# A change to a kernel

A Trainium2 kernel in raw Bass for eight cores. Each change is traced through the code before it is run; then its result is given, and at the end why.

## The inputs

From the reference program:

~~~python
D_MODEL = 1024
BATCH = 4
SEQ = 4096
DEPTH = 1
HGRN_HEADS = 4
HGRN_KEY_DIM = 128
HGRN_VAL_DIM = (D_MODEL // 2) // HGRN_HEADS
HGRN_KEY_WIDTH = HGRN_HEADS * HGRN_KEY_DIM
HGRN_WIDTH = HGRN_HEADS * HGRN_VAL_DIM
CHUNK = 64
POOL_WINDOWS = (2, 4, 8, 16)
POOL_GROUPS = len(POOL_WINDOWS)
POOL_WIDTH = D_MODEL - HGRN_WIDTH
POOL_GROUP_DIM = POOL_WIDTH // POOL_GROUPS
POOL_MAX_W = max(POOL_WINDOWS)
MIX_WIDTH = HGRN_WIDTH + POOL_WIDTH
IN_WIDTH = 2 * HGRN_KEY_WIDTH + 2 * HGRN_WIDTH + POOL_WIDTH
MEM_LEN = 256
XATTN_HEADS = 4
XATTN_HEAD_DIM = D_MODEL // XATTN_HEADS
D_FF = 4 * D_MODEL
EPS = 1e-6
def setup_inputs(seed: int = 0) -> dict:
    key = jax.random.key(seed)
    ks = jax.random.split(key, 24)
    f32 = jnp.float32
    def dense(k, shape, fan_in):
        return jax.random.normal(k, shape, f32) * (fan_in ** -0.5)
    def gain(k, shape):
        return 1.0 + 0.02 * jax.random.normal(k, shape, f32)
    return {
        "x": jax.random.normal(ks[0], (BATCH, SEQ, D_MODEL), f32),
        "mem": jax.random.normal(ks[1], (BATCH, MEM_LEN, D_MODEL), f32),
        "norm_mix_g": gain(ks[2], (DEPTH, D_MODEL)),
        "w_in": dense(ks[3], (DEPTH, D_MODEL, IN_WIDTH), D_MODEL),
        "lb_logits": 0.5 * jax.random.normal(ks[4], (DEPTH + 1, HGRN_KEY_WIDTH), f32),
        "hgrn_norm_g": gain(ks[5], (DEPTH, HGRN_HEADS, HGRN_VAL_DIM)),
        "w_pool": dense(ks[6], (DEPTH, POOL_GROUPS, POOL_GROUP_DIM, POOL_GROUP_DIM), POOL_GROUP_DIM),
        "pool_scale": gain(ks[7], (DEPTH, POOL_WIDTH)),
        "w_out": dense(ks[8], (DEPTH, MIX_WIDTH, D_MODEL), MIX_WIDTH),
        "norm_x_g": gain(ks[9], (DEPTH, D_MODEL)),
        "norm_mem_g": gain(ks[10], (DEPTH, D_MODEL)),
        "w_xq": dense(ks[11], (DEPTH, D_MODEL, XATTN_HEADS, XATTN_HEAD_DIM), D_MODEL),
        "w_xk": dense(ks[12], (DEPTH, D_MODEL, XATTN_HEADS, XATTN_HEAD_DIM), D_MODEL),
        "w_xv": dense(ks[13], (DEPTH, D_MODEL, XATTN_HEADS, XATTN_HEAD_DIM), D_MODEL),
        "w_xo": dense(ks[14], (DEPTH, XATTN_HEADS, XATTN_HEAD_DIM, D_MODEL), D_MODEL),
        "norm_ffn_g": gain(ks[15], (DEPTH, D_MODEL)),
        "w_ff1": dense(ks[16], (DEPTH, D_MODEL, D_FF), D_MODEL),
        "w_ff2": dense(ks[17], (DEPTH, D_FF, D_MODEL), D_FF),
        "final_norm_g": gain(ks[18], (D_MODEL,)),
    }
~~~

## The kernel

This version passes the check below. Parts that the changes do not touch are left out, as marked.

~~~python
import contextlib
import numpy as np
import concourse.bass as bass
import concourse.mybir as mybir
from concourse.bass_utils import run_bass_kernel_spmd
F32 = mybir.dt.float32
BF16 = mybir.dt.bfloat16
AF = mybir.ActivationFunctionType
ALU = mybir.AluOpType
AX = mybir.AxisListType
D = 1024
NTOK = 2048
# ... lines 13 to 15 left out
NORMS = (["P0", "P1", "P2", "P3", "M", "m0", "m1", "m2", "m3"] + [f"X{a}" for a in range(4)]
         + [f"F{a}" for a in range(4)] + [f"Z{a}" for a in range(4)])
NI = {n: i for i, n in enumerate(NORMS)}
GAIN = {"P": G_MIX, "M": G_MEM, "m": G_MIX, "X": G_X, "F": G_FFN, "Z": G_FIN}
XT = [1, 2, 3, 0]
MSLOT = {0: 1, 1: 2, 2: 0, 3: 1}
XSLOT = {0: 3, 1: 2, 2: 0, 3: 1}
IN_P, IN_F, IN_Q, IN_G, IN_V, OUT0 = 0, 1, 2, 3, 4, 5
# ... lines 24 to 27 left out
def build_program():
    nc = bass.Bass("TRN2", target_bir_lowering=False, dynamic_dma_scratch_size=4096)
    def din(name, shape):
        return nc.dram_tensor(name, list(shape), F32, kind="ExternalInput").ap()
    x_d = din("x", [4, 128, 8, 512])
    xp_d = din("xp", [4, 128, 8, 512])
# ... lines 34 to 36 left out
    w_xq_d = din("w_xq", [2, 128, 8, 512])
    w_xk_d = din("w_xk", [2, 128, 8, 512])
    w_xv_d = din("w_xv", [2, 128, 8, 512])
    w_xo_d = din("w_xo", [2, 128, 8, 512])
# ... lines 41 to 51 left out
    a_d = nc.dram_tensor("a_spill", [128, 8192], BF16, kind="Internal").ap()
    vo_d = nc.dram_tensor("vo_spill", [128, 8192], BF16, kind="Internal").ap()
    es = contextlib.ExitStack()
    with es:
        def sb(name, shape, dt):
            return es.enter_context(nc.sbuf_tensor("sb_" + name, list(shape), dt))
        def sem(name):
            return nc.alloc_semaphore(name=name)
        wreg = sb("wreg", [128, 7, 8, 512], BF16)
        xt = sb("xt", [128, 4, 8, 512], F32)
        scr = sb("scr", [128, 23168], F32)
        ident = sb("ident", [128, 128], BF16)
        ones = sb("ones", [128, 128], BF16)
# ... lines 65 to 70 left out
        psc = sb("psc", [128, 4], F32)
# ... lines 72 to 77 left out
        def view(off, nbytes, dtype=F32, pattern=None, **kw):
            ap = scr[:, int(off * 256):int(off * 256) + nbytes // 4]
            if dtype == BF16:
                ap = ap.bitcast(BF16)
            return ap if pattern is None else ap.rearrange(pattern, **kw)
        def xview(off, nbytes, dtype=F32, pattern=None, **kw):
            ap = xt[:, 3].rearrange("p k t -> p (k t)")[:, int(off * 256):int(off * 256) + nbytes // 4]
            if dtype == BF16:
                ap = ap.bitcast(BF16)
            return ap if pattern is None else ap.rearrange(pattern, **kw)
        hT = [view(8 * i, 8192, BF16, "p (k t) -> p k t", k=8) for i in range(2)]
# ... lines 89 to 96 left out
        th = view(60.5, 8192, F32, "p (h t) -> p h t", h=4)
# ... lines 98 to 100 left out
        sq = [view(80.5 + i, 1024, BF16) for i in range(2)]
        kd = view(82.5, 2048, BF16, "p (h t) -> p h t", h=2)
        kdT = view(84.5, 2048, BF16, "p (h n k) -> p h n k", h=2, n=4)
# ... lines 104 to 107 left out
        sT = xview(8, 2048, BF16, "p (h t) -> p h t", h=2)
        osq = xview(10, 2048, BF16, "p (h t) -> p h t", h=2)
        wps = xview(10, 1024, BF16, "p (g c) -> p g c", g=4)
        sbf = xview(12, 2048, BF16, "p (h n c) -> p h n c", h=2, n=4)
        wst = xview(14, 2048, F32, "p (g c) -> p g c", g=4)
        ones512 = view(57, 1024, BF16)
        Dp = [Db[:, 0], Db[:, 1], view(86.5, 2048), view(88.5, 2048)]
        memT = xview(0, 8192, F32, "p (k m) -> p k m", k=8)
# ... lines 116 to 132 stand in the diff
        pe_f = [view(48 + 4 * i, 4096, F32, "p (h m) -> p h m", h=4) for i in range(2)]
        pn = [view(56 + 2 * i, 2048, BF16, "p (h m) -> p h m", h=4) for i in range(2)]
        hf = [view(o, 8192, BF16, "p (k t) -> p k t", k=8) for o in (16, 24, 40, 68.5)]
        uT = hT
        rtmp = [view(76.5, 2048), view(78.5, 2048), view(82.5, 2048)]
        ffw = [wreg[:, i] for i in range(7)] + [unit(32), unit(48), unit(60.5)]
# ... lines 139 to 144 stand in the diff
        def spread(ap, n, w):
            return ap.rearrange("p (c o) -> p c o", o=1).to_broadcast([128, n, w])
        psum = es.enter_context(nc.psum_tensor("psum", [128, 8, 512], F32))
        bank = [psum[:, b, :] for b in range(8)]
        bank_bf = [psum[:, b, :].bitcast(BF16) for b in range(8)]
        NB = 7
        full = [sem(f"bank_full{b}") for b in range(8)]
        x_in = [[sem(f"x_in{s}_{c}") for c in range(4)] for s in range(4)]
        w_in = [sem(f"w_in{i}") for i in range(5)]
        wo_in = [sem(f"w_out_in{i}") for i in range(2)]
        kv_in = {n: [sem(f"{n}_in{i}") for i in range(2)] for n in ("xq", "xk", "xv", "xo")}
        ff_in = [sem(f"ff_in{i}") for i in range(16)]
        c_in = [sem(f"const_in{i}") for i in range(5)]
# ... lines 158 to 164 stand in the diff
        xs_out = [sem(f"x_spilled{c}") for c in range(4)]
        y_out = [sem(f"y_out{c}") for c in range(4)]
        s_set = sem("ones_set")
# ... lines 168 to 173 stand in the diff
        s_rs = sem("norm_rs")
        s_hT = sem("hT")
        s_th = sem("tanh_f")
        s_ln = sem("log_f")
        s_scan = sem("scan")
# ... lines 179 to 189 left out
        s_kd = sem("kd")
        s_kdT = sem("kdT")
        s_va = sem("v_act")
        s_vd = sem("v_dve")
        s_sT = sem("sT")
# ... lines 195 to 205 left out
        s_wps = sem("wps")
# ... lines 207 to 209 left out
        s_kva = sem("kv_act")
        s_kvd = sem("kv_dve")
# ... lines 212 to 220 left out
        def hT_n(n, kc=7):
            return 8 * NI[n] + kc + 1
# ... lines 223 to 249 left out
        def pe_prog(pe):
# ... lines 251 to 253 left out
            def take(key, name, *read):
                i = place.get(name, 0)
                place[name] = i + 1
                b = ring[name][i % len(ring[name])]
                for s, n in emptied[b]:
                    pe.wait_ge(s, n)
                emptied[b] = list(read)
                n_full[b] += 1
                fills[key] = (b, n_full[b])
                return b
            def need_hT(n, kc=7):
                pe.wait_ge(s_hT, hT_n(n, kc))
            def sums(n, kc):
                w = 256 if n == "M" else 512
                if kc == 0 and NI[n] > 0:
# ... lines 269 to 277 stand in the diff
                    ins = pe.matmul(bank[b], w[:, kc, c0:c0 + 128], src[:, kc, :], start=(kc == 0), stop=(kc == 7))
                ins.then_inc(full[b], 1)
            def in_w(u):
                pe.wait_ge(w_in[u], 16)
                return wreg[:, u]
            def f_proj(T, h, name):
                proj(("f", T, h), name, (s_th, 4 * T + h + 1), in_w(IN_F), 128 * h, hT[T % 2])
            def v_proj(T, n, name):
                w = in_w(IN_V)
                b = take(("v", T, n), name, ((s_vd if n % 2 else s_va), 2 * T + n // 2 + 1))
                for kc in range(8):
                    ins = pe.matmul(bank[b], hT[T % 2][:, kc, 128 * n:128 * n + 128], w[:, kc, :], start=(kc == 0),
                                    stop=(kc == 7))
                ins.then_inc(full[b], 1)
# ... lines 292 to 294 left out
            def kd_T(T, p, name):
                b = take(("kdT", T, p), name, (s_kdT, 2 * T + p + 1))
                if T < 4:
                    pe.wait_ge(s_ke, 2 * T + p + 1)
                else:
                    pe.wait_ge(s_kd, 2 * (T - 4) + p + 1)
# ... lines 301 to 307 stand in the diff
                pe.wait_ge(s_kdT, 2 * T + p + 1)
                b = take(("pf", T, p), "P", (s_stp, 4 * T + 2 * p + 2))
                for hh in range(2):
                    h = 2 * p + hh
                    for n in range(4):
                        ins = pe.matmul(bank[b][:, 128 * hh:128 * hh + 128], kdT[:, hh, n, :],
                                        vtok[:, n, 128 * h:128 * h + 128], start=(n == 0), stop=(n == 3))
                ins.then_inc(full[b], 1)
            pe.wait_ge(s_set, 1)
            for kc in range(8):
                sums("P0", kc)
            for i in range(3):
# ... lines 320 to 341 stand in the diff
                for kc in range(8):
                    ins = pe.matmul(bank[b][:, 16 * g:16 * g + 16], w[:, kc, 128 * g:128 * g + 128], hT[1][:, kc, 496:512],
                                    start=(kc == 0), stop=(kc == 7))
            ins.then_inc(full[b], 1)
            need_hT("M")
            def kv_proj(nm, w, place0):
                for jp in range(4):
                    if jp % 2 == 0:
                        pe.wait_ge(kv_in[nm][jp // 2], 16)
                    b = take((nm, jp), "P", ((s_kvd if jp % 2 else s_kva), place0 + jp // 2 + 1))
                    for jj in range(2):
                        j4 = (2 * jp + jj) % 4
                        for kc in range(8):
# ... lines 355 to 392 stand in the diff
                bb = [take(("p", m, g), "G", (s_pb, 4 * m + g + 1)) for g in range(3)]
                for kc in range(8):
                    need_hT(f"m{m}", kc)
                    for g in range(3):
                        ins = pe.matmul(bank[bb[g]], w[:, kc, 128 * g:128 * g + 128], src[:, kc, :], start=(kc == 0),
                                        stop=(kc == 7))
                        if kc == 7:
                            ins.then_inc(full[bb[g]], 1)
                proj(("p", m, 3), "G", (s_pb, 4 * m + 4), w, 384, src)
            def scores(m, h, name):
# ... lines 403 to 406 left out
                for n in range(4):
                    lo = 128 * n
# ... lines 409 to 422 left out
            def chain(m, p):
# ... lines 424 to 427 left out
                for n in range(4):
                    lo = 128 * n
# ... lines 430 to 453 left out
            def out_proj(m, dc, name):
# ... lines 455 to 459 left out
                for kc in (4, 5, 6, 7, 0, 1, 2, 3):
                    if kc >= 4:
                        pe.wait_ge(s_pw, pw[m, kc - 4, "pooled"])
                        src = pooled[m % 2][:, kc - 4, :]
                    else:
                        pe.wait_ge(s_mix, 4 * m + kc + 1)
                        src = mixL[:, kc, :]
                    ins = pe.matmul(bank[b], w[:, kc, c0:c0 + 128], src, start=(kc == 4), stop=(kc == 3))
                ins.then_inc(full[b], 1)
            def body(i):
# ... lines 470 to 472 left out
                nxt = f"m{i + 1}" if i < 3 else "X0"
# ... lines 474 to 514 left out
                sums(nxt, 7)
                if back:
                    o_sums(m, 1)
                for n in range(4):
# ... lines 519 to 524 stand in the diff
            p_proj(0)
            for i in range(4):
                body(i)
            def att_scores(a, n, name):
# ... lines 529 to 531 left out
                for hp in range(2):
# ... lines 533 to 536 left out
                    ins.then_inc(full[b], 1)
            def att_T(a, n, name):
                k = 4 * a + n
                b = take(("T", a, n), name, (s_pt, k + 1))
                for j in range(8):
                    h, mc = divmod(j, 2)
# ... lines 543 to 597 left out
            for a in range(4):
                nxt = ("X2", "X3", "F0", "F1")[a]
# ... lines 600 to 633 left out
        def act_prog(a):
            def wait_full(key):
                b, n = fills[key]
                a.wait_ge(full[b], n)
                return b
            def rs(n):
                w = 256 if n == "M" else 512
                i = NI[n]
                acc = bank[NB][:, 0:w]
                a.wait_ge(s_sum, 8 * i + 8)
                a.activation(out=acc, in_=acc, func=AF.Ln, scale=1.0 / D, bias=EPS).then_inc(s_nln, 1)
                a.wait_ge(s_nln, i + 1)
                a.activation(out=acc, in_=acc, func=AF.Exp, scale=-0.5).then_inc(s_rs, 1)
# ... lines 647 to 651 left out
            def ln_f(T, p):
                for h in (2 * p, 2 * p + 1):
# ... lines 654 to 657 left out
                    else:
                        a.wait_ge(s_scan, 4 * 4)
                        if 4 * (T - 4) + h >= 2:
                            a.wait_ge(s_qe, 4 * (T - 4) + h - 1)
                    a.activation(out=Lb[:, h % 2, :], in_=th[:, h, :], func=AF.Ln, scale=lsc[h], bias=lbi[h]).then_inc(s_ln, 1)
            def copy_v(T, n):
# ... lines 664 to 668 left out
                a.copy(vtok[:, n, :], bank[b]).then_inc(s_va, 1)
            def kdT_copy(T, p):
                b = wait_full(("kdT", T, p))
                if 2 * T + p > 0:
# ... lines 673 to 686 stand in the diff
                ln_f(T, 1)
                if T:
                    kdT_copy(T - 1, 1)
                for p in range(2):
                    a.wait_ge(s_ext, 2 * T + p + 1)
                    for h in (2 * p, 2 * p + 1):
                        ins = a.activation(out=Dp[h], in_=Dp[h], func=AF.Exp, scale=-1.0, bias=pv[:, h:h + 1])
                    ins.then_inc(s_ed, 1)
                    if T:
                        a.wait_ge(s_stp, 4 * (T - 1) + 2 * p + 2)
# ... lines 697 to 702 stand in the diff
                return ap[:, 2 * jp:2 * jp + 2, :].rearrange("p j m -> p (j m)")
            for jp in (0, 2):
# ... lines 705 to 734 stand in the diff
                    h = 2 * p + hh
                    if n > 0:
                        a.wait_ge(s_st, st_n(m, h, n - 1))
                    elif m > 0:
# ... lines 739 to 741 left out
                    if n == 0 and (m or p):
                        pm, pp = (m, 0) if p else (m - 1, 1)
                        wait_full(("ob", pm, 2 * pp + hh))
                    a.copy(sbf[:, hh, n, :], Sst[:, n % 2, h, :]).then_inc(s_sbf, 1)
# ... lines 746 to 761 left out
            def exps(i, p):
# ... lines 763 to 767 left out
                a.activation(out=Df, in_=Lf, func=AF.Exp, scale=-1.0).then_inc(s_ed, 1)
# ... lines 769 to 774 left out
            def silu_g(i, h):
# ... lines 776 to 783 stand in the diff
                m = i - 1
                back = i > 0
                T = 4 + i
                nxt = f"m{i + 1}" if i < 3 else "X0"
# ... lines 788 to 824 left out
                    o_rms(m)
# ... lines 826 to 833 stand in the diff
                a.wait_ge(s_mx, k + 1)
# ... lines 835 to 841 left out
            def att_norm(at, n):
# ... lines 843 to 847 left out
                for h in range(4):
                    a.activation(out=pn[r][:, h, :], in_=pe_f[r][:, h, :], func=AF.Copy,
                                 scale=stat[:, r, 8 + h:9 + h]).then_inc(s_pn, 1)
# ... lines 851 to 924 left out
        def dve_prog(v):
            def wait_full(key):
                b, n = fills[key]
                v.wait_ge(full[b], n)
                return b
            def norm(n, src, dst, kcs=range(8)):
                w = 256 if n == "M" else 512
                v.wait_ge(s_rs, NI[n] + 1)
                for kc in kcs:
                    v.scalar_tensor_tensor(dst[:, kc, :], src[:, kc, :], gcol(n, kc), bank[NB][:, 0:w], ALU.mult,
                                           ALU.mult).then_inc(s_hT, 1)
            def copy_v(T, n):
                b = wait_full(("v", T, n))
                if T and T <= 4:
                    wait_full(("pf", T - 1, 1))
# ... lines 940 to 946 stand in the diff
            v.tensor_scalar(small[:, 4:8], small[:, 0:4], -0.25, -0.25, ALU.mult, ALU.add).then_inc(s_sm, 1)
            v.tensor_scalar(small[:, 8:12], small[:, 0:4], 0.25, 0.25, ALU.mult, ALU.add).then_inc(s_sm, 1)
            v.tensor_scalar(small[:, 12:16], small[:, 0:4], -0.25, 0.75, ALU.mult, ALU.add).then_inc(s_sm, 1)
            norm("P0", xt[:, 0], hT[0])
            v.wait_ge(s_sm, 4)
            v.wait_ge(s_set, 3)
            for T in range(4):
# ... lines 954 to 970 left out
                def steps(q):
                    for h in range(4):
# ... lines 973 to 976 left out
                        v.scalar_tensor_tensor(Sst[:, 1 - q % 2, h, :], Sst[:, q % 2, h, :], pv[:, 4 + h:5 + h],
                                               bank[b][:, 128 * (h % 2):128 * (h % 2) + 128], ALU.mult, ALU.add).then_inc(s_stp, 1)
                if T:
                    steps(T - 1)
                copy_v(T, 1)
# ... lines 982 to 1015 stand in the diff
                                ALU.mult).then_inc(s_sT, 1)
            def states(m, p):
                v.wait_ge(s_exs, 2 * (4 + m) + p + 1)
                for n in range(4):
                    for h in (2 * p, 2 * p + 1):
# ... lines 1021 to 1030 left out
                        v.scalar_tensor_tensor(Sst[:, 1 - n % 2, h, :], Sst[:, n % 2, h, :], hv[:, p, c:c + 1],
                                               bank[b][:, 128 * n:128 * n + 128], ALU.mult, ALU.add).then_inc(s_st, 1)
# ... lines 1033 to 1038 stand in the diff
                    v.wait_ge(s_osq, 4 * m + h + 1)
                    v.scalar_tensor_tensor(og[h], bank[b], gno[:, h:h + 1], gate[:, h, :], ALU.mult,
                                           ALU.mult).then_inc(s_og, 1)
            def mix(m):
# ... lines 1043 to 1045 left out
                for h in range(4):
                    b, _ = fills["os", m, h]
                    v.wait_ge(s_og, 4 * m + h + 1)
                    v.tensor_tensor(mixL[:, h, :], og[h], bank[b], ALU.mult).then_inc(s_mix, 1)
# ... lines 1050 to 1062 left out
            def extract(i, p):
                v.wait_ge(s_scan, 4 * (4 + i) + 2 * p + 2)
# ... lines 1065 to 1073 left out
            def sub(i, p):
                v.tensor_tensor(L3, D3, D3[:, :, 31:32].to_broadcast([128, 16, 64]), ALU.subtract).then_inc(s_sub, 1)
# ... lines 1076 to 1083 stand in the diff
                v.scalar_tensor_tensor(ke[:, 2 * p:2 * p + 2, :], th[:, 2 * p:2 * p + 2, :], -1.0, Db, ALU.add,
                                       ALU.mult).then_inc(s_ke, 1)
            def mult_q2(i, p):
# ... lines 1087 to 1089 left out
                v.tensor_tensor(q2[:, 2 * p:2 * p + 2, :].rearrange("p h (n j) -> p (h n) j", n=8),
                                qe[:, 2 * p:2 * p + 2, :].rearrange("p h (n j) -> p (h n) j", n=8),
                                spread(e[:, 0:16], 16, 64), ALU.mult).then_inc(s_q2, 1)
# ... lines 1093 to 1101 left out
            for i in range(4):
# ... lines 1103 to 1119 left out
                nxt = f"m{i + 1}" if i < 3 else "X0"
                src = xt[:, MSLOT[i + 1]] if i < 3 else xt[:, XSLOT[XT[0]]]
# ... lines 1122 to 1130 left out
                norm(nxt, src, hT[(i + 1) % 2], range(4, 8))
                if back:
                    mix(m)
                scan(i, 0)
# ... lines 1135 to 1140 stand in the diff
                mult_qe(i, 1)
                mult_ke(i, 0)
# ... lines 1143 to 1154 stand in the diff
                mult_qe(i, 3)
                mult_ke(i, 1)
# ... lines 1157 to 1162 stand in the diff
                wait_full(("S", a, n, 0))
                wait_full(("S", a, n, 1))
# ... lines 1165 to 1256 left out
        def pool_prog(p):
            def wait_full(key):
                b, n = fills[key]
# ... lines 1260 to 1271 stand in the diff
                        p.wait_ge(x_in[slot][kc // 2], 16 * nth)
                return ready
            def load_in(u):
                p.dma_start(out=wreg[:, u], in_=w_in_d[u]).then_inc(w_in[u], 16)
            def load_ff(i):
# ... lines 1277 to 1310 stand in the diff
                    step[0] += 1
                    ins.then_inc(s_pw, 1)
# ... lines 1313 to 1319 stand in the diff
                if m >= 2:
                    wait_full(("out", m - 2, 7))
                for g in range(4):
                    p.wait_ge(s_pb, 4 * m + g + 1)
                    p.wait_ge(s_pw, pw[m, g, "head"])
                    now, sh = pbuf[g], 1
                    for i in range(g + 1):
                        to, lo = ptmp[i % 2], 2 * sh - 1
                        p.wait_ge(s_pw, step[0])
                        done(p.tensor_tensor(to[:, lo:528], now[:, lo:528], now[:, lo - sh:528 - sh], ALU.add))
                        now, sh = to, 2 * sh
                    p.wait_ge(s_pw, pw[m, g, "sum"])
                    if m == 0:
                        p.wait_ge(c_in[4], 16)
                        done(p.tensor_tensor(now[:, 16:32], now[:, 16:32], icnt[:, g, :], ALU.mult))
                        done(p.tensor_scalar(now[:, 32:528], now[:, 32:528], 1.0 / POOL_W[g], 0.0, ALU.mult, ALU.add))
                    else:
                        done(p.tensor_scalar(now[:, 16:528], now[:, 16:528], 1.0 / POOL_W[g], 0.0, ALU.mult, ALU.add))
                    p.wait_ge(s_pw, pw[m, g, "mean"])
                    done(p.tensor_tensor(pooled[m % 2][:, g, :], now[:, 16:528], pbuf[g][:, 16:528], ALU.subtract))
                    done(p.tensor_copy(halo[:, g, :], pbuf[g][:, 512:528]))
            def kd_of(m, pr):
                p.wait_ge(s_ke, 2 * (4 + m) + pr + 1)
                p.wait_ge(s_exs, 2 * (4 + m) + pr + 1)
                T, pp = (4 + m, 0) if pr else (3 + m, 1)
                wait_full(("kdT", T, pp))
                p.tensor_tensor(kd.rearrange("p h (n j) -> p (h n) j", n=8),
                                ke[:, 2 * pr:2 * pr + 2, :].rearrange("p h (n j) -> p (h n) j", n=8),
                                spread(hv[:, pr, 16:32], 16, 64), ALU.mult).then_inc(s_kd, 1)
# ... lines 1349 to 1361 left out
            for i in range(4):
                if i:
                    kd_of(i - 1, 1)
                if i < 3:
# ... lines 1366 to 1377 stand in the diff
            squares("X1", xa(1), after_resid(1))
            squares("X2", xa(2), after_resid(2))
# ... lines 1380 to 1417 left out
        def sp_prog(s):
            def wait_full(key):
                b, n = fills[key]
                s.wait_ge(full[b], n)
# ... lines 1422 to 1430 stand in the diff
            s.wait_ge(w_in[IN_F], 16)
            load_x(xp_d, 1, 1)
            load_x(xp_d, 2, 2)
            s.wait_ge(s_hT, hT_n("P0"))
            load_x(xp_d, 3, 0)
            s.dma_start(out=memT, in_=mem_d).then_inc(m_in, 16)
            s.wait_ge(s_hT, hT_n("P1"))
# ... lines 1438 to 1450 stand in the diff
                s.dma_start(out=xs_d[:, 2 * c:2 * c + 2, :], in_=xt[:, MSLOT[0], 2 * c:2 * c + 2, :]).then_inc(xs_out[c], 16)
            for c in range(4):
# ... lines 1453 to 1460 stand in the diff
                s.dma_start(out=xt[:, 3, 2 * c:2 * c + 2, :], in_=xs_d[:, 2 * c:2 * c + 2, :]).then_inc(x_in[3][c], 16)
            for a in range(4):
                for c in range(4):
                    s.wait_ge(s_hT, hT_n(f"Z{a}", 2 * c + 1))
                    s.dma_start(out=y_d[XT[a]][:, 2 * c:2 * c + 2, :],
                                in_=xt[:, XSLOT[XT[a]], 2 * c:2 * c + 2, :]).then_inc(y_out[c], 16)
# ... lines 1467 to 1486 left out
def _constants():
    ident = np.eye(128, dtype=np.float32)
# ... lines 1489 to 1494 left out
def kernel(x, mem, norm_mix_g, w_in, lb_logits, hgrn_norm_g, w_pool, pool_scale, w_out,
# ... lines 1496 to 1529 left out
    for core in range(8):
        b, half = divmod(core, 2)
# ... lines 1532 to 1540 left out
    for core in range(8):
        b, half = divmod(core, 2)
# ... lines 1543 to 1545 left out
~~~

## The check

Each version is built for the chip and then run in the instruction-level simulator with its race detector on. The run must end, and the outputs must be finite and agree with the reference within bounds. A version can fail by a data race, a semaphore race, a deadlock, NaN or inf, wrong values, a read of memory that it has not written, or a refusal by the build. The simulator fills memory that was never written with NaN and refuses most reads of bytes that still belong to an earlier tile.

## Change 1, to the kernel above

~~~diff
--- before.py
+++ after.py
@@ -116,17 +116,19 @@
         hm = xview(8, 4096, BF16, "p (k m) -> p k m", k=8)
         kT = xview(12, 4096, BF16, "p (j m) -> p j m", j=8)
         vT = xview(0, 4096, BF16, "p (j m) -> p j m", j=8)
+        sqp = [view(32 + i, 1024, BF16) for i in range(8)]
+        kdp = [kd, view(40, 2048, BF16, "p (h t) -> p h t", h=2)]
         def unit(off):
             return view(off, 8192, BF16, "p (k c) -> p k c", k=8)
+        x0_flat = xt[:, 0].rearrange("p k t -> p (k t)").bitcast(BF16)
         xk_w = [wreg[:, 5], wreg[:, 6]]
         xv_w = [unit(16), unit(24)]
-        xq_w = [unit(32), unit(40)]
-        xo_w = [unit(48), wreg[:, IN_G]]
-        A0 = wreg[:, 5:7].rearrange("p u k c -> p (u k c)")
-        VO0 = view(16, 16384, BF16)
+        xq_w = [x0_flat[:, 4096 * i:4096 * i + 4096].rearrange("p (k c) -> p k c", k=8) for i in range(2)]
+        xo_w = [wreg[:, 5], wreg[:, 6]]
+        Ast = [xview(4 + 4 * i, 4096, BF16, "p (d c) -> p d c", d=2) for i in range(2)]
+        VO0 = x0_flat
         A1 = wreg[:, 0:2].rearrange("p u k c -> p (u k c)").rearrange("p (d c) -> p d c", d=8)
         VO1 = wreg[:, 2:4].rearrange("p u k c -> p (u k c)").rearrange("p (j c) -> p j c", j=8)
-        A0v = A0.rearrange("p (d c) -> p d c", d=8)
         VO0v = VO0.rearrange("p (j c) -> p j c", j=8)
         hq = hT
         PT = [view(60.5, 8192, BF16, "p (j t) -> p j t", j=8), view(32, 8192, BF16, "p (j t) -> p j t", j=8)]
@@ -139,6 +141,10 @@
         cq = [small[:, 4 + h:5 + h] for h in range(4)]
         lsc = [small[:, 8 + h:9 + h] for h in range(4)]
         lbi = [small[:, 12 + h:13 + h] for h in range(4)]
+        def sq_at(n, kc):
+            return sqp[kc] if NI[n] <= NI["m0"] else sq[kc % 2]
+        def sq_n(n, kc):
+            return 8 * NI[n] - 4 + kc + 1 if NI[n] else kc // 2 + 1
         def gcol(n, kc):
             c = 8 * GAIN[n[0]] + kc
             return gains[:, c:c + 1]
@@ -158,7 +164,7 @@
         cb_in = [sem(f"cst_in{i}") for i in range(3)]
         m_in = sem("mem_in")
         wp_in = sem("w_pool_in")
-        a_out = sem("a_spilled")
+        a_out = [sem(f"a_spilled{i}") for i in range(2)]
         vo_out = sem("vo_spilled")
         a_in = sem("a_back")
         vo_in = sem("vo_back")
@@ -168,6 +174,7 @@
         s_sm = sem("small_dve")
         s_sma = sem("small_act")
         s_sq = sem("sq_pool")
+        s_sq0 = sem("sq_first")
         s_sqz = sem("sq_act")
         s_sum = sem("norm_sum")
         s_nln = sem("norm_ln")
@@ -269,9 +276,11 @@
                     pe.wait_ge(s_hT, 8 * NI[n])
                 if n[0] == "Z":
                     pe.wait_ge(s_sqz, 8 * int(n[1]) + kc + 1)
+                elif n == "P0" and kc % 2:
+                    pe.wait_ge(s_sq0, kc // 2 + 1)
                 else:
-                    pe.wait_ge(s_sq, 8 * NI[n] + kc + 1)
-                pe.matmul(bank[NB][:, 0:w], ones[:], sq[kc % 2][:, 0:w], start=(kc == 0), stop=(kc == 7)).then_inc(s_sum, 1)
+                    pe.wait_ge(s_sq, sq_n(n, kc))
+                pe.matmul(bank[NB][:, 0:w], ones[:], sq_at(n, kc)[:, 0:w], start=(kc == 0), stop=(kc == 7)).then_inc(s_sum, 1)
             def proj(key, name, read, w, c0, src):
                 b = take(key, name, read)
                 for kc in range(8):
@@ -301,7 +310,7 @@
                 for hh in range(2):
                     for n in range(4):
                         lo = 512 * hh + 128 * n
-                        ins = pe.transpose(bank_bf[b][:, lo:lo + 128], kd[:, hh, 128 * n:128 * n + 128], ident[:])
+                        ins = pe.transpose(bank_bf[b][:, lo:lo + 128], (kdp[p] if T < 4 else kd)[:, hh, 128 * n:128 * n + 128], ident[:])
                 ins.then_inc(full[b], 1)
             def prefix_states(T, p):
                 need_v(T)
@@ -320,22 +329,23 @@
                 pe.wait_ge(cb_in[i], 16)
             for T in range(4):
                 need_hT(f"P{T}")
-                nxt = f"P{T + 1}" if T < 3 else "M"
                 for h in range(4):
                     f_proj(T, h, "P")
-                    sums(nxt, 2 * h)
-                    sums(nxt, 2 * h + 1)
+                    if T < 2:
+                        sums(f"P{T + 1}", 2 * h)
+                        sums(f"P{T + 1}", 2 * h + 1)
                 if T:
                     kd_T(T - 1, 0, "P")
-                v_proj(T, 0, "P")
-                v_proj(T, 1, "P")
-                if T:
-                    kd_T(T - 1, 1, "P")
-                    prefix_states(T - 1, 0)
-                v_proj(T, 2, "P")
-                if T:
-                    prefix_states(T - 1, 1)
-                v_proj(T, 3, "P")
+                for n in range(4):
+                    v_proj(T, n, "P")
+                    if T in (1, 2):
+                        sums(("P3", "M")[T - 1], 2 * n)
+                        sums(("P3", "M")[T - 1], 2 * n + 1)
+                    if T and n == 1:
+                        kd_T(T - 1, 1, "P")
+                        prefix_states(T - 1, 0)
+                    if T and n == 2:
+                        prefix_states(T - 1, 1)
             w = in_w(IN_P)
             b = take(("halo",), "P", (s_halo, 1))
             for g in range(4):
@@ -355,38 +365,39 @@
                             ins = pe.matmul(bank[b][:, 256 * jj:256 * jj + 256], w[jp // 2][:, kc, 128 * j4:128 * j4 + 128],
                                             hm[:, kc, :], start=(kc == 0), stop=(kc == 7))
                     ins.then_inc(full[b], 1)
+                    if nm == "xk":
+                        sums("m0", 2 * jp)
+                        sums("m0", 2 * jp + 1)
             kv_proj("xk", xk_w, 0)
             kd_T(3, 0, "P")
             kv_proj("xv", xv_w, 2)
             kd_T(3, 1, "P")
             prefix_states(3, 0)
             prefix_states(3, 1)
-            pe.wait_ge(s_kva, 2)
-            pe.wait_ge(s_kvd, 2)
-            for dc in range(8):
-                if dc % 4 == 0:
-                    pe.wait_ge(kv_in["xq"][dc // 4], 16)
-                for hp in range(2):
-                    b = take(("A", dc, hp), "P", ((s_kvd if hp else s_kva), 4 + dc + 1))
-                    for hh in range(2):
+            def fold_attention():
+                pe.wait_ge(s_kva, 4)
+                pe.wait_ge(s_kvd, 4)
+                for dc in range(8):
+                    if dc % 4 == 0:
+                        pe.wait_ge(kv_in["xq"][dc // 4], 16)
+                    for hp in range(2):
+                        b = take(("A", dc, hp), "P", ((s_kvd if hp else s_kva), 4 + dc + 1))
+                        for hh in range(2):
+                            for e in range(2):
+                                j = 4 * hp + 2 * hh + e
+                                ins = pe.matmul(bank[b][:, 256 * hh:256 * hh + 256],
+                                                xq_w[dc // 4][:, j, 128 * (dc % 4):128 * (dc % 4) + 128], kT[:, j, :],
+                                                start=(e == 0), stop=(e == 1))
+                        ins.then_inc(full[b], 1)
+                for half in range(2):
+                    pe.wait_ge(kv_in["xo"][half], 16)
+                    for i in range(8):
+                        h, mc = divmod(i, 2)
+                        b = take(("VO", half, i), "P", ((s_kvd if i % 2 else s_kva), 12 + 4 * half + i // 2 + 1))
                         for e in range(2):
-                            j = 4 * hp + 2 * hh + e
-                            ins = pe.matmul(bank[b][:, 256 * hh:256 * hh + 256],
-                                            xq_w[dc // 4][:, j, 128 * (dc % 4):128 * (dc % 4) + 128], kT[:, j, :],
+                            ins = pe.matmul(bank[b], vT[:, 2 * h + e, 128 * mc:128 * mc + 128], xo_w[half][:, 2 * h + e, :],
                                             start=(e == 0), stop=(e == 1))
-                    ins.then_inc(full[b], 1)
-                sums("m0", dc)
-            pe.wait_ge(s_kva, 4)
-            pe.wait_ge(s_kvd, 4)
-            for k, half in enumerate((1, 0)):
-                pe.wait_ge(kv_in["xo"][half], 16)
-                for i in range(8):
-                    h, mc = divmod(i, 2)
-                    b = take(("VO", half, i), "P", ((s_kvd if i % 2 else s_kva), 12 + 4 * k + i // 2 + 1))
-                    for e in range(2):
-                        ins = pe.matmul(bank[b], vT[:, 2 * h + e, 128 * mc:128 * mc + 128], xo_w[half][:, 2 * h + e, :],
-                                        start=(e == 0), stop=(e == 1))
-                    ins.then_inc(full[b], 1)
+                        ins.then_inc(full[b], 1)
             def p_proj(m):
                 w = in_w(IN_P)
                 src = hT[m % 2]
@@ -519,6 +530,8 @@
                     v_proj(T, n, "G")
                 if i < 3:
                     p_proj(i + 1)
+                if i == 0:
+                    fold_attention()
                 if back:
                     for dc in range(8):
                         out_proj(m, dc, "OUT")
@@ -673,14 +686,18 @@
                     pT, pp = (T, 0) if p else (T - 1, 1)
                     wait_full(("pf", pT, pp) if pT < 4 else ("st", pT - 4, 2 * pp + 1))
                 a.copy(kdT.rearrange("p h n k -> p (h n k)"), bank_bf[b]).then_inc(s_kdT, 1)
+            for kc in range(1, 8, 2):
+                a.wait_ge(x_in[0][kc // 2], 16)
+                a.activation(out=sq_at("P0", kc), in_=xt[:, 0, kc, :], func=AF.Square).then_inc(s_sq0, 1)
+            rs("P0")
             a.wait_ge(s_sm, 1)
             a.activation(out=small[:, 0:4], in_=small[:, 16:20], func=AF.Tanh, scale=0.5).then_inc(s_sma, 1)
-            rs("P0")
             a.wait_ge(s_sm, 4)
             for T in range(4):
                 for h in range(4):
                     tanh_f(T, h)
-                rs(f"P{T + 1}" if T < 3 else "M")
+                if T < 2:
+                    rs(f"P{T + 1}")
                 ln_f(T, 0)
                 if T:
                     kdT_copy(T - 1, 0)
@@ -697,6 +714,8 @@
                     a.activation(out=pv[:, 4 + 2 * p:6 + 2 * p], in_=pv[:, 2 * p:2 * p + 2], func=AF.Exp).then_inc(s_exs, 1)
                 copy_v(T, 0)
                 copy_v(T, 2)
+                if T in (1, 2):
+                    rs(("P3", "M")[T - 1])
             b = wait_full(("halo",))
             a.copy(halo[:].rearrange("p g t -> p (g t)"), bank[b][:, 0:64]).then_inc(s_halo, 1)
             def flat(ap, jp):
@@ -705,30 +724,34 @@
                 b = wait_full(("xk", jp))
                 a.copy(flat(kT, jp), bank[b]).then_inc(s_kva, 1)
             kdT_copy(3, 0)
+            rs("m0")
             for jp in (0, 2):
                 b = wait_full(("xv", jp))
                 a.copy(flat(vT, jp), bank[b]).then_inc(s_kva, 1)
             kdT_copy(3, 1)
-            for dc in range(8):
-                b = wait_full(("A", dc, 0))
-                a.activation(out=A0v[:, dc, 0:512], in_=bank[b], func=AF.Copy, scale=1.0 / 16).then_inc(s_kva, 1)
-            rs("m0")
-            for half in (1, 0):
-                for i in range(0, 8, 2):
-                    b = wait_full(("VO", half, i))
-                    a.copy(VO0v[:, i, 512 * half:512 * half + 512], bank[b]).then_inc(s_kva, 1)
-            a.wait_ge(wp_in, 16)
-            a.wait_ge(c_in[3], 16)
-            wait_full(("A", 7, 1))
-            for g in range(4):
-                a.activation(out=wps[:, g, :], in_=wst[:, g, :], func=AF.Copy, scale=psc[:, g:g + 1]).then_inc(s_wps, 1)
+            def copy_A(dcs):
+                for dc in dcs:
+                    b = wait_full(("A", dc, 0))
+                    if dc >= 4:
+                        a.wait_ge(a_out[dc // 2 % 2], 16)
+                    a.activation(out=Ast[dc // 2 % 2][:, dc % 2, 0:512], in_=bank[b], func=AF.Copy,
+                                 scale=1.0 / 16).then_inc(s_kva, 1)
+            def copy_VO():
+                for half in range(2):
+                    for i in range(0, 8, 2):
+                        b = wait_full(("VO", half, i))
+                        wait_full(("A", 7, 1))
+                        a.copy(VO0v[:, i, 512 * half:512 * half + 512], bank[b]).then_inc(s_kva, 1)
+                a.wait_ge(a_out[1], 32)
+                a.wait_ge(wp_in, 16)
+                a.wait_ge(c_in[3], 16)
+                for g in range(4):
+                    a.activation(out=wps[:, g, :], in_=wst[:, g, :], func=AF.Copy, scale=psc[:, g:g + 1]).then_inc(s_wps, 1)
             def copy_p(m):
                 for g in range(4):
                     b = wait_full(("p", m, g))
                     if m:
                         a.wait_ge(s_pw, pw[m - 1, g, "halo"])
-                    else:
-                        wait_full(("VO", 0, 7))
                     a.copy(pbuf[g][:, 16:528], bank[b]).then_inc(s_pb, 1)
             def states_bf(m, p, n):
                 for hh in range(2):
@@ -776,8 +799,6 @@
                 b = wait_full(("g", i, h))
                 if i:
                     a.wait_ge(s_og, 4 * (i - 1) + h + 1)
-                else:
-                    a.wait_ge(vo_out, 16)
                 a.activation(out=gate[:, h, :], in_=bank[b], func=AF.Silu).then_inc(s_g, 1)
             copy_p(0)
             for i in range(4):
@@ -826,8 +847,14 @@
                 if i < 3:
                     copy_p(i + 1)
                 exps(i, 0)
+                if i == 0:
+                    copy_A(range(4))
                 ln_f(T, 1)
+                if i == 0:
+                    copy_A(range(4, 8))
                 exps(i, 1)
+                if i == 0:
+                    copy_VO()
             def att_exp(at, n):
                 k = 4 * at + n
                 r = k % 2
@@ -940,7 +967,7 @@
                 elif T:
                     wait_full(("ob", T - 5, 3))
                 v.tensor_copy(vtok[:, n, :], bank[b]).then_inc(s_vd, 1)
-            for i in range(5):
+            for i in range(2):
                 v.wait_ge(c_in[i], 16)
             v.tensor_tensor(small[:, 16:20], lbl[:, 4:8], lbl[:, 0:4], ALU.subtract).then_inc(s_sm, 1)
             v.wait_ge(s_sma, 1)
@@ -982,34 +1009,45 @@
                 copy_v(T, 3)
                 for p in range(2):
                     if 2 * T + p > 0:
-                        wait_full(("kdT", T, 0) if p else ("kdT", T - 1, 1))
+                        if T:
+                            wait_full(("kdT", T - 1, p))
                     v.wait_ge(s_ed, 2 * T + p + 1)
                     for h in (2 * p, 2 * p + 1):
-                        ins = v.scalar_tensor_tensor(kd[:, h % 2, :], th[:, h, :], -1.0, Dp[h], ALU.add, ALU.mult)
+                        ins = v.scalar_tensor_tensor(kdp[p][:, h % 2, :], th[:, h, :], -1.0, Dp[h], ALU.add, ALU.mult)
                     ins.then_inc(s_ke, 1)
             def flat(ap, jp):
                 return ap[:, 2 * jp:2 * jp + 2, :].rearrange("p j m -> p (j m)")
             for jp in (1, 3):
                 b = wait_full(("xk", jp))
                 v.tensor_copy(flat(kT, jp), bank[b]).then_inc(s_kvd, 1)
+            norm("m0", xt[:, MSLOT[0]], hT[0], range(4))
             for jp in (1, 3):
                 b = wait_full(("xv", jp))
                 v.tensor_copy(flat(vT, jp), bank[b]).then_inc(s_kvd, 1)
+                if jp == 1:
+                    norm("m0", xt[:, MSLOT[0]], hT[0], range(4, 8))
             steps(3)
-            for dc in range(8):
-                b = wait_full(("A", dc, 1))
-                v.tensor_scalar(A0v[:, dc, 512:1024], bank[b], 1.0 / 16, 0.0, ALU.mult, ALU.add).then_inc(s_kvd, 1)
-            norm("m0", xt[:, MSLOT[0]], hT[0])
-            for half in (1, 0):
-                for i in range(1, 8, 2):
-                    b = wait_full(("VO", half, i))
-                    v.tensor_copy(VO0v[:, i, 512 * half:512 * half + 512], bank[b]).then_inc(s_kvd, 1)
+            def copy_A(dcs):
+                for dc in dcs:
+                    b = wait_full(("A", dc, 1))
+                    if dc >= 4:
+                        v.wait_ge(a_out[dc // 2 % 2], 16)
+                    v.tensor_scalar(Ast[dc // 2 % 2][:, dc % 2, 512:1024], bank[b], 1.0 / 16, 0.0, ALU.mult,
+                                    ALU.add).then_inc(s_kvd, 1)
+            def copy_VO():
+                for half in range(2):
+                    for i in range(1, 8, 2):
+                        b = wait_full(("VO", half, i))
+                        v.tensor_copy(VO0v[:, i, 512 * half:512 * half + 512], bank[b]).then_inc(s_kvd, 1)
             def mask_scores(m, h):
                 b = wait_full(("sc", m, h))
                 if h >= 2:
                     wait_full(("ob", m, h - 2))
                 elif m:
                     wait_full(("ob", m - 1, h + 2))
+                else:
+                    v.wait_ge(a_out[0], 32)
+                    v.wait_ge(a_out[1], 32)
                 v.tensor_tensor(sT[:, h % 2, :].rearrange("p (n t) -> p n t", n=4),
                                 bank[b].rearrange("p (n t) -> p n t", n=4),
                                 mask[:].rearrange("p (o t) -> p o t", o=1).to_broadcast([128, 4, 128]),
@@ -1033,6 +1071,7 @@
             def o_gate(m, p):
                 for h in (2 * p, 2 * p + 1):
                     b = wait_full(("ob", m, h))
+                    v.wait_ge(c_in[2], 16)
                     v.wait_ge(s_g, 4 * m + h + 1)
                     if h < 2:
                         v.wait_ge(s_ke, 2 * (4 + m) + 2)
@@ -1076,8 +1115,6 @@
             def mult_qe(i, h):
                 v.wait_ge(s_ec, 2 * i + h // 2 + 1)
                 v.wait_ge(s_q, 4 * i + h + 1)
-                if i == 0:
-                    v.wait_ge(vo_out, 16)
                 v.scalar_tensor_tensor(qe[:, h, :], qs[:, h, :], cq[h], Lb[:, h % 2, :], ALU.mult, ALU.mult).then_inc(s_qe, 1)
             def mult_ke(i, p):
                 v.wait_ge(s_ed, 2 * (4 + i) + p + 1)
@@ -1135,6 +1172,8 @@
                 scan(i, 1)
                 extract(i, 0)
                 sub(i, 0)
+                if i == 0:
+                    copy_A((0, 1))
                 r(0)
                 r(1)
                 mult_qe(i, 0)
@@ -1143,12 +1182,16 @@
                 r(2)
                 mult_q2(i, 0)
                 mult_x(i, 0)
+                if i == 0:
+                    copy_A((2, 3, 4, 5))
                 r(3)
                 scan(i, 2)
                 scan(i, 3)
                 r(4)
                 extract(i, 1)
                 sub(i, 1)
+                if i == 0:
+                    copy_A((6, 7))
                 r(5)
                 r(6)
                 mult_qe(i, 2)
@@ -1157,6 +1200,8 @@
                 r(7)
                 mult_q2(i, 1)
                 mult_x(i, 1)
+                if i == 0:
+                    copy_VO()
             def att_max(a, n):
                 k = 4 * a + n
                 b, _ = fills["S", a, n, 0]
@@ -1260,12 +1305,15 @@
                 p.wait_ge(full[b], n)
             def squares(n, src, ready):
                 w = 256 if n == "M" else 512
-                for kc in range(8):
+                for kc in range(0, 8, 1 if NI[n] else 2):
                     ready(kc)
                     i = 8 * NI[n] + kc
-                    if i >= 2:
-                        p.wait_ge(s_sum, i - 1)
-                    p.tensor_tensor(sq[kc % 2][:, 0:w], src[:, kc, :], src[:, kc, :], ALU.mult).then_inc(s_sq, 1)
+                    if NI[n] > NI["m0"]:
+                        if n != "m1" or kc >= 2:
+                            p.wait_ge(s_sum, i - 1)
+                    elif NI[n]:
+                        p.wait_ge(s_sum, i - 7)
+                    p.tensor_tensor(sq_at(n, kc)[:, 0:w], src[:, kc, :], src[:, kc, :], ALU.mult).then_inc(s_sq, 1)
             def loaded(slot, nth):
                 def ready(kc):
                     if kc % 2 == 0:
@@ -1277,34 +1325,35 @@
                 kind, q, half, to = FFW[i]
                 src = w_ff1_d if kind == "1" else w_ff2_d
                 p.dma_start(out=ffw[to], in_=src[2 * q + half]).then_inc(ff_in[i], 16)
-            load_in(IN_F)
+            def load_kv(nm, w, src):
+                for half in range(2):
+                    p.dma_start(out=w[half], in_=src[half]).then_inc(kv_in[nm][half], 16)
+            def mem_ready(kc):
+                p.wait_ge(m_in, 16)
             p.memset(ones[:], 1.0).then_inc(s_set, 1)
             p.memset(ones512, 1.0).then_inc(s_set, 1)
             p.memset(Sst[:], 0.0).then_inc(s_set, 1)
+            p.wait_ge(x_in[0][1], 16)
+            load_in(IN_F)
             p.dma_start(out=ident[:], in_=cst_d[:, 0:128]).then_inc(cb_in[0], 16)
             p.dma_start(out=mask[:], in_=cst_d[:, 128:256]).then_inc(cb_in[1], 16)
             p.dma_start(out=smask[:], in_=cst_d[:, 256:768]).then_inc(cb_in[2], 16)
             squares("P0", xt[:, 0], loaded(0, 1))
             load_in(IN_V)
             squares("P1", xt[:, 1], loaded(1, 1))
+            squares("P2", xt[:, 2], loaded(2, 1))
+            load_kv("xk", xk_w, w_xk_d)
+            squares("P3", xt[:, 0], loaded(0, 2))
+            load_kv("xv", xv_w, w_xv_d)
             load_in(IN_P)
-            for half in range(2):
-                p.dma_start(out=xk_w[half], in_=w_xk_d[half]).then_inc(kv_in["xk"][half], 16)
-            squares("P2", xt[:, 2], loaded(2, 1))
-            for half in range(2):
-                p.dma_start(out=xv_w[half], in_=w_xv_d[half]).then_inc(kv_in["xv"][half], 16)
-            squares("P3", xt[:, 0], loaded(0, 2))
-            def mem_ready(kc):
-                p.wait_ge(m_in, 16)
-            for half in range(2):
-                p.dma_start(out=xq_w[half], in_=w_xq_d[half]).then_inc(kv_in["xq"][half], 16)
             squares("M", memT, mem_ready)
-            for half in (1, 0):
-                p.dma_start(out=xo_w[half], in_=w_xo_d[half]).then_inc(kv_in["xo"][half], 16)
             load_in(IN_Q)
+            load_in(IN_G)
             squares("m0", xt[:, MSLOT[0]], loaded(MSLOT[0], 2))
-            wait_full(("VO", 1, 7))
-            load_in(IN_G)
+            p.wait_ge(s_hT, hT_n("P3"))
+            load_kv("xq", xq_w, w_xq_d)
+            wait_full(("xk", 3))
+            load_kv("xo", xo_w, w_xo_d)
             step = [0]
             def windows(m):
                 def done(ins):
@@ -1313,7 +1362,7 @@
                 for g in range(4):
                     if m == 0:
                         p.wait_ge(s_halo, 1)
-                        wait_full(("VO", 0, 7))
+                        p.wait_ge(s_scan, 16)
                     else:
                         p.wait_ge(s_pw, pw[m - 1, g, "halo"])
                     done(p.tensor_copy(pbuf[g][:, 0:16], halo[:, g, :]))
@@ -1366,12 +1415,12 @@
                     squares(f"m{i + 1}", xt[:, MSLOT[i + 1]], loaded(MSLOT[i + 1], (2, 3, 3)[i]))
                 else:
                     squares("X0", xa(0), after_resid(0))
+                windows(i)
+                kd_of(i, 0)
                 if i == 0:
-                    p.wait_ge(a_out, 16)
+                    wait_full(("VO", 1, 7))
                     for half in range(2):
                         p.dma_start(out=wreg[:, OUT0 + half], in_=w_out_d[half]).then_inc(wo_in[half], 16)
-                windows(i)
-                kd_of(i, 0)
             wait_full(("v", 7, 3))
             load_ff(0)
             kd_of(3, 1)
@@ -1422,9 +1471,9 @@
             def load_x(src, tile, slot):
                 for c in range(4):
                     s.dma_start(out=xt[:, slot, 2 * c:2 * c + 2, :], in_=src[tile][:, 2 * c:2 * c + 2, :]).then_inc(x_in[slot][c], 16)
-            load_x(xp_d, 0, 0)
             s.dma_start(out=gains[:], in_=gains_d[:, :]).then_inc(c_in[0], 16)
             s.dma_start(out=lbl[:], in_=lbl_d[:, :]).then_inc(c_in[1], 16)
+            load_x(xp_d, 0, 0)
             s.dma_start(out=gno[:], in_=gno_d[:, :]).then_inc(c_in[2], 16)
             s.dma_start(out=psc[:], in_=psc_d[:, :]).then_inc(c_in[3], 16)
             s.dma_start(out=icnt[:].rearrange("p g t -> p (g t)"), in_=icnt_d[:, :]).then_inc(c_in[4], 16)
@@ -1438,13 +1487,15 @@
             load_x(x_d, 0, MSLOT[0])
             s.wait_ge(s_hT, hT_n("P2"))
             load_x(x_d, 1, MSLOT[1])
-            s.wait_ge(s_kva, 12)
-            s.wait_ge(s_kvd, 12)
-            s.dma_start(out=a_d, in_=A0).then_inc(a_out, 16)
+            for i in range(4):
+                s.wait_ge(s_kva, 4 + 2 * i + 2)
+                s.wait_ge(s_kvd, 4 + 2 * i + 2)
+                s.dma_start(out=a_d[:, 2048 * i:2048 * i + 2048], in_=Ast[i % 2].rearrange("p d c -> p (d c)")).then_inc(a_out[i % 2], 16)
             s.dma_start(out=wst.rearrange("p g c -> p (g c)"), in_=w_pool_d).then_inc(wp_in, 16)
             s.wait_ge(s_kva, 20)
             s.wait_ge(s_kvd, 20)
             s.dma_start(out=vo_d, in_=VO0).then_inc(vo_out, 16)
+            s.wait_ge(vo_out, 16)
             load_x(x_d, 2, MSLOT[2])
             for c in range(4):
                 s.wait_ge(s_res, res_out(0, 2 * c + 1))
@@ -1453,8 +1504,11 @@
                 s.wait_ge(xs_out[c], 16)
                 s.dma_start(out=xt[:, MSLOT[3], 2 * c:2 * c + 2, :], in_=x_d[3][:, 2 * c:2 * c + 2, :]).then_inc(x_in[MSLOT[3]][c], 16)
             wait_full(("f", 7, 3))
+            s.wait_ge(a_out[0], 32)
+            s.wait_ge(a_out[1], 32)
             s.dma_start(out=wreg[:, 0:2].rearrange("p u k c -> p (u k c)"), in_=a_d).then_inc(a_in, 16)
             wait_full(("g", 3, 3))
+            s.wait_ge(vo_out, 16)
             s.dma_start(out=wreg[:, 2:4].rearrange("p u k c -> p (u k c)"), in_=vo_d).then_inc(vo_in, 16)
             wait_full(("out", 3, 7))
             for c in range(4):
~~~

### Trace

1. Hunks in order.
- Buffers: `sqp` (scr 32–40), `kdp[1]` (40–42); `xq_w` and `VO0` both become `x0_flat` (xt slot 0); `xo_w` becomes wreg 5, 6; `Ast` at xview 4–8 and 8–12; A0 is gone.
- Helpers `sq_at`, `sq_n`; `a_out` becomes two semaphores; new `s_sq0`.
- PE: `sums` waits, `kdp` in `kd_T`, sums of P3 and M moved behind `v_proj`, sums of m0 into `xk`, `fold_attention` moved into body 0.
- ACT: odd squares of P0, moved `rs` calls, `copy_A`/`copy_VO` in body 0, removed `vo_out` and VO waits.
- DVE: only `c_in[0:2]` at the start, `kdp`, split m0 norm, copies in body 0, waits on `a_out` and `c_in[2]`.
- Pool: `squares` waits, load order, `windows` wait, later w_out load.
- SP: four A chunks, `vo_out` wait, read-back waits.

2. Square counts. NI is P0=0, P3=3, M=4, m0=5, m1=6. Pool does P0 at kc 0, 2, 4, 6, so `s_sq` is 4 after P0; `sq_n` gives 1..4 there. P1 kc=0 gives 8-4+0+1=5, the fifth increment. Odd kc of P0 wait for `s_sq0` 1..4, matching ACT's four increments. Later norms add eight each.

3. Is a square slot overwritten early? For P1..m0, `p.wait_ge(s_sum, i - 7)`: P1 kc=0 waits 1, P1 kc=7 waits 8, m0 kc=7 (i=47) waits 40, each time the previous norm's sum of that kc. m1 moves to the two `sq` tiles: kc 0 and 1 find them unused, kc=2 (i=50) waits 49, the first m1 sum. m2 kc=0 (i=56) waits 55, the sum of m1 kc=6. Slots hold.

4. Bank 7 and hT with the moved sums. `sums("P3", 0)` sits after `v_proj(1, 0)` and waits `s_hT` 24, norm P2. DVE runs that norm in lines left out before `steps`; ACT's `rs("P2")` precedes `ln_f`, and its sums ran in f_proj of T=1. Does DVE need later PE work before norm P2? `steps(0)` does, but it is printed after that region. `rs("P3")` follows the last P3 sum, issued after `v_proj(1, 3)`, so norm P3 cannot overwrite hT[1] while T=1 is read. M repeats this at T=2. For m0, sums follow PE's T=2 reads of hT[0], and the Trainium skill, in "TensorE: Matmul & The Clock Gate", says matmuls complete in program order.

5. Scratch 32–42. First writer of `kdp[1]`: `scalar_tensor_tensor(kdp[p]...)`; it waits `kdT(T-1, p)` for T>0, the read of the same tile. `kd_of(0, 0)` writes kd after `kdT(3, 1)`, hence after `kdT(3, 0)`. Can Pool's `windows(0)` touch this region early? Its tile addresses are left out, but `squares("m1")` comes first and its kc=2 waits `s_sum` 49, a PE sum after every m0 sum, xv read and `kd_T(3, 1)`. `copy_p(0)` waits for p_proj(0), also later on PE. The removed VO wait protected the old xq/xo homes at 32–56, which no longer hold them; `ones512` is covered by `s_scan` 16.

6. Slot 0 of xt. xq is loaded after `hT_n("P3")`, when norm P3, the last reader of that tile, is finished. `VO0` covers exactly the same 16 KiB as both xq halves. ACT waits `("A", 7, 1)`; DVE waits for a VO bank, which PE fills after all A matmuls. SP spills it at 20/20, then `s.wait_ge(vo_out, 16)` before loading tile 2 there. That load is the third for slot 0, matching nth 3 in `(2,3,3)`.

7. Ast counts. xk and xv give 2+2=4 on each of `s_kva`, `s_kvd`. Chunk i waits 4+2i+2: 6, 8, 10, 12, meaning dc 2i+1 is done. Slot `dc // 2 % 2`: dc 0,1→0; 2,3→1; 4,5→0; 6,7→1. dc=4 waits `a_out[0]` 16. Could chunk 2 fill that count? It is issued at 10, after dc 4 and 5 passed their waits, so only chunk 0 can. The DMA page of the Trainium skill warns about two DMAs in flight sharing a semaphore; here the second cannot start before the first reached 16. Chunk i holds rows 2i, 2i+1 of the old layout, at 2048·i: equal.

8. Slot 3 neighbours. Ast[0] replaces memT's upper half and Ast[1] replaces hm; both are dead once PE's xk and xv have run. wst (14–16) overwrites kT after 12/12, when all A banks were copied. wps (10–11) waits `a_out[1]` 32. sT waits 32 on both semaphores at m=0, h<2; h≥2 waits `ob(0, h-2)`. sbf (12–14) is written by ACT after its A copies.

9. Deadlock in body 0. PE enters the fold after `p_proj(1)`. ACT reaches `copy_A(range(4))` after `copy_p(1)` and `exps(0, 0)`; DVE takes dc 0, 1 after `sub(0, 0)`, then `mult_qe`, whose `s_ec` came from those `exps`, then dc 2–5. ACT's `ln_f(4, 1)` needs `s_qe` 1 and 2, which DVE issues before dc 2. dc 4 needs chunk 0, sent at 6/6; dc 6 needs chunk 1 at 8/8. ACT reads A(7, 0) while DVE may wait in `scan(0, 2)`; that scan has its `ln_f` already, and fill 14 needs an older bank, of which DVE emptied up to A(5, 1), fill 11, and ACT A(6, 0), fill 12. Any ring of two or more banks moves. `exps(0, 1)` then waits on `extract(0, 1)`, free of VO. VO is drained at the end by both.

10. Weights. xo goes to wreg 5, 6 after `("xk", 3)`; w_out follows `("VO", 1, 7)`, and Pool's earlier `kd_of(0, 0)` needs only DVE's `mult_ke(0, 0)` and ACT's `exps`. IN_G's wreg 3 has no earlier tenant now. The PE readers of `s_wps` and `wo_in` are in lines left out; a read in body 0 before the fold would hang, but nothing printed shows one.

11. Constants. gno gains `c_in[2]`, psc and icnt have `c_in[3]` and `c_in[4]` at their readers. IN_F waits `x_in[0][1]`, which SP issues unconditionally. ACT's removed `vo_out` before gate and DVE's before qe guarded VO0 at scr 16; xv there is read by PE before the g and q projections.

12. Weighing. No printed line shows a fault. The riskiest new access is writing VO0 over xq in slot 0, closed by `wait_full(("A", 7, 1))` and PE order; next is the reuse of Ast, closed by the `a_out` waits. The remaining doubt is the unseen reader of wps and w_out. The forecast is a pass.

Verdict before the run: it passes the check (chance of passing: 77 in 100).

### Result

The version passed the check. It also gave the right result on a Trainium2 chip.

## Why change 1 passed

A near version failed with a data race:

~~~text
RaceCondition: Single-core race (core 0)
WRITE(sb_xt) without proper synchronization with prior op READ(sb_xt) that updates a_spilled1 to 32, but this WRITE only waited on a_spilled1 >= 16. The prior op is SDMA packets on HWDGE queue of SP (qSPDynamicHW) engines 0,1,2,3,4,5,6,7,8,9,10,11,12,13,14,15 (#33 on engine 0).
Prior Instruction I-12260 :  SP DMACopy out=[dt.bfloat16@a_spill_set+6144:[[8192, 128], [1, 2048]]] in=[dt.bfloat16@sb_xt_set+28672:[[32768, 128], [1, 2048]]] queue=qSPDynamicHW mode=Copy oob_is_err=True cce_op=AluOpType.bypass single_packet=False ant_dge_precooked=True  update:S[a_spilled1]+=16
[cut]
~~~

From that version to this one:

~~~diff
--- before.py
+++ after.py
@@ -743,4 +743,5 @@
                         wait_full(("A", 7, 1))
                         a.copy(VO0v[:, i, 512 * half:512 * half + 512], bank[b]).then_inc(s_kva, 1)
+                a.wait_ge(a_out[1], 32)
                 a.wait_ge(wp_in, 16)
                 a.wait_ge(c_in[3], 16)
@@ -1045,4 +1046,7 @@
                 elif m:
                     wait_full(("ob", m - 1, h + 2))
+                else:
+                    v.wait_ge(a_out[0], 32)
+                    v.wait_ge(a_out[1], 32)
                 v.tensor_tensor(sT[:, h % 2, :].rearrange("p (n t) -> p n t", n=4),
                                 bank[b].rearrange("p (n t) -> p n t", n=4),
~~~

The easiest place to break is the reuse of `Ast[1]`, KiB 8–12 of xt slot 3. Its last reader is SP's spill of chunk 3, issued at 12/12, and that DMA is still reading when the engines have finished their copies.

Two of the later tiles that lie there are `wps` (10–11), written by ACT, and `sT` (8–10), written by DVE. The copies of dc 6 and 7 waited only `a_out` at 16, which proves chunk 1 and not chunk 3. Now `a.wait_ge(a_out[1], 32)` holds `wps`. For m = 0, h < 2, `v.wait_ge(a_out[1], 32)` holds `sT`; h ≥ 2 follows on DVE.

The near version lacked both. Its message names a read of sb_xt at 28672, which is 24576 + 4096 bf16 elements, so 8 KiB into slot 3. Its destination, 6144 = 3 × 2048, is chunk 3. The write had waited only `a_spilled1 >= 16`. The writer is cut off; `wps` or `sT` is likely.

The deciding rule is in the message: the second DMA on this semaphore is done at 32.

The trace in hindsight. The forecast was right. Step 8 decided it: it gives the 32 waits in front of `wps` and `sT`. Step 7's counts recount correctly: 6, 8, 10, 12, slots 0, 1, 0, 1.

Step 10 is false in "needs only DVE's `mult_ke(0, 0)` and ACT's `exps`": `kd_of(0, 0)` also waits for `("kdT", 3, 1)`, which PE fills before body 0, so no cycle follows.

Step 8 passes over `osq` (10–12), which also overlaps `Ast[1]` and whose writer is left out. Step 10's doubt about readers of `wps` and w_out, step 9's ring length, and step 11's claim of what the removed `vo_out` waits guarded all rest on left-out lines. The pass settles in the simulator, and on the chip for the run made, that no hang arises.

To carry over. When a staging buffer is spilled in several DMAs that share a semaphore and later tiles are laid over it, check that each first writer waits for the count of the last spill of that slot, not the count that sufficed for its reuse.
